# A change to a kernel

A Trainium2 kernel in raw Bass. Each change is traced through the code before it is run; then its result is given, and at the end why.

## The inputs

From the reference program:

~~~python
D_MODEL = 2048
BATCH = 1
SEQ = 256
DEPTH = 1
N_HEADS = 8
HEAD_DIM = 128
ATTN_DIM = N_HEADS * HEAD_DIM
IDX_HEADS = 16
IDX_DIM = 64
TOPK_MAX = 256
Q_BLOCK = 128
NUM_BUCKETS = 32
MAX_DISTANCE = 128
CONV_CH = 1024
CONV_WIDTH = 31
D_FF = 5632
FFN_RES_WEIGHT = 0.5
EPS = 1e-6
IN_SPLITS = (ATTN_DIM,
             ATTN_DIM,
             ATTN_DIM,
             IDX_HEADS * IDX_DIM,
             IDX_DIM,
             IDX_HEADS,
             2 * CONV_CH,
             2 * D_MODEL)
IN_DIM = int(sum(IN_SPLITS))
IN_OFFSETS = tuple(int(o) for o in np.cumsum(IN_SPLITS)[:-1])
kernel_name = "hybrid_dsa_conformer_gated_macaron"
_drawn_inputs = setup_inputs
def setup_inputs(seed: int = 0) -> dict:
    key = jax.random.key(seed)
    ks = iter(jax.random.split(key, 32))
    f32 = jnp.float32
    def w(shape, fan_in):
        return jax.random.normal(next(ks), (DEPTH,) + shape, f32) * fan_in ** -0.5
    def gain(n):
        return 1.0 + 0.05 * jax.random.normal(next(ks), (DEPTH, n), f32)
    def small(n, s=0.02):
        return s * jax.random.normal(next(ks), (DEPTH, n), f32)
    x = jax.random.normal(next(ks), (BATCH, SEQ, D_MODEL), f32)
    rel_bias = 0.5 * jax.random.normal(next(ks), (NUM_BUCKETS, N_HEADS), f32)
    return {
        "x": x,
        "rel_bias": rel_bias,
        "ffn1_pre_g": gain(D_MODEL),
        "ffn1_wg": w((D_MODEL, D_FF), D_MODEL),
        "ffn1_wu": w((D_MODEL, D_FF), D_MODEL),
        "ffn1_wd": w((D_FF, D_MODEL), D_FF),
        "ffn1_post_g": gain(D_MODEL),
        "mix_pre_g": gain(D_MODEL),
        "w_in": w((D_MODEL, IN_DIM), D_MODEL),
        "b_gate": small(2 * D_MODEL, 0.1),
        "w_o": w((ATTN_DIM, D_MODEL), ATTN_DIM),
        "conv_dw": w((CONV_WIDTH, CONV_CH), CONV_WIDTH),
        "conv_dw_b": small(CONV_CH),
        "conv_ln_g": gain(CONV_CH),
        "conv_ln_b": small(CONV_CH),
        "w_pw2": w((CONV_CH, D_MODEL), CONV_CH),
        "w_out": w((D_MODEL, D_MODEL), D_MODEL),
        "mix_post_g": gain(D_MODEL),
        "ffn2_pre_g": gain(D_MODEL),
        "ffn2_wg": w((D_MODEL, D_FF), D_MODEL),
        "ffn2_wu": w((D_MODEL, D_FF), D_MODEL),
        "ffn2_wd": w((D_FF, D_MODEL), D_FF),
        "ffn2_post_g": gain(D_MODEL),
    }
def setup_inputs(seed=0):
    import zlib
    import numpy as np
    out = dict(_drawn_inputs(seed))
    spreads = {}
    factors = {'conv_ln_b': 4.273, 'ffn2_post_g': 3.581}
    for name, (base, spread) in spreads.items():
        noise = np.random.default_rng([zlib.crc32(name.encode()), seed]).standard_normal(out[name].shape)
        drawn = base * np.exp(spread * noise) if base else spread * noise
        out[name] = __import__('jax').numpy.asarray(drawn.astype(out[name].dtype))
    for name, factor in factors.items():
        out[name] = (out[name] * factor).astype(out[name].dtype)
    return out
~~~

## The kernel

This version passes the check below. Parts that the changes do not touch are left out, as marked.

~~~python
import numpy as np
import concourse.bass as bass
from concourse import mybir
from contextlib import ExitStack
P = 128
D = 2048
SEQ = 256
TT = SEQ // P
KT = D // P
FF = 5632
FT = FF // P
CW = 512
EPS = 1e-6
HEADS, HD = 8, 128
IH, IDIM = 16, 64
CONV = 1024
CT = CONV // P
TAPS = 31
PAD = TAPS - 1
TOPK = 64
BUCKETS = 32
RING = 4
SK = 2
BLK = D // CW
KB = CW // P
NH = 2 * BLK
HW = CW // 2
# ... lines 28 to 38 left out
UP_CHUNKS = FF // CW
UP_SLABS = 2 * KT // SK
DOWN_SLABS = FT // SK
FFN_LEFT = [2, 2]
FFN_SLABS = UP_CHUNKS * UP_SLABS + BLK * DOWN_SLABS
def mix_chunks():
    plan = [("a0", 8, 0), ("gt0", 8, 1), ("kiwi", 4, None), ("a1", 8, 0), ("gt1", 8, 1)]
    plan += [(f"qk{i}", 8, i % 2) for i in range(6)]
    plan += [(f"v{i}", 8, i) for i in range(2)]
    plan += [(f"gc{i}", 8, i % 2) for i in range(BLK)]
# ... lines 49 to 55 stand in the diff
        at += slabs
        if buf is not None:
            freed[buf] += 1
    return table, at, freed
MIX, MIX_END, MIX_FREED = mix_chunks()
SEVEN = (1, 3, 5, 6)
SUMMED = UP_CHUNKS - 1
DOWN_SEVEN = (9, 11, 13, 15, 17, 19)
PLAIN = [q for q in range(DOWN_SLABS) if q not in DOWN_SEVEN]
FRONT = PLAIN[:1] + [q for two in zip(PLAIN[1:], DOWN_SEVEN) for q in two]
REST = [q for q in PLAIN if q not in FRONT]
HALF_SLABS = 2 * DOWN_SLABS
REST2, REST3 = HALF_SLABS + 2 * len(FRONT), HALF_SLABS + 2 * len(FRONT) + len(REST)
CONVERT = {0: (0,), 1: (1,), 2: (2,), 3: (3, 4), 4: (5,), 5: (6,), 6: (7,), 7: (8,), 8: (9,), 10: (10,)}
# ... lines 70 to 75 stand in the diff
M1, M5, M6, M7 = range(4)
C11, C21, C12, C22 = range(4)
S5, S6, S3, S7 = range(4)
P_SUM, R_SUM, Z_SUM = range(3)
def build(nc, x, rel_bias, f1_wg, f1_wu, f1_wd, f1_post, w_in, b_gate, w_o, conv_dw,
          w_pw2, w_out, mix_post, f2_wg, f2_wu, f2_wd, f2_post,
# ... lines 82 to 85 left out
    with ctx:
        at = [nc.sbuf_base + (-nc.sbuf_base) % 64]
        WORD = 2048
        def sb(name, shape, dt=f32, over=None):
            size = 4 * int(np.prod(shape[1:]))
            size += -size % 32
            off = at[0] if over is None else over
            if over is None:
                at[0] += size
            return nc.alloc_sbuf_tensor_at(name, shape, dt, offset=off), off
        ident, _ = sb("ident", [P, P])
        mean_w, _ = sb("mean_w", [P, P])
        vec, _ = sb("vec", [P, 80])
        fsq, _ = sb("fsq", [P, TT, BLK])
        stat, _ = sb("stat", [P, 56])
        minus_half, _ = sb("minus_half", [P, 1])
        at[0] += -at[0] % WORD
        wsum, _ = sb("wsum", [P, 3, CW])
        wsum_hi, _ = sb("wsum_hi", [P, 3, CW], f32r)
        res, _ = sb("res", [P, TT, D])
        act_hi, o_act = sb("act_hi", [P, NH, TT, 2, P], f32r)
        act_lo, _ = sb("act_lo", [P, NH, TT, 2, P], f32r)
        fout, _ = sb("fout", [P, NH, TT, HW], over=o_act)
        raw, _ = sb("raw", [P, RING, SK * CW])
        whi, _ = sb("whi", [P, RING, SK * CW], f32r)
        wlo, _ = sb("wlo", [P, RING, SK * CW], f32r)
# ... lines 112 to 114 left out
        h_f, _ = sb("h_f", [P, FT, SEQ], over=o_hlo)
        gpost, o_gpost = sb("gpost", [P, D])
# ... lines 117 to 119 left out
        junk, _ = sb("junk", [P, D], over=o_nat)
        bgate, o_bgate = sb("bgate", [P, 2, CW])
        assert o_bgate == o_sg + 4 * TT * CW
        comb, _ = sb("comb", [P, 4, CW], over=o_sg)
        down_wsum_lo, _ = sb("down_wsum_lo", [P, 3, CW], f32r, over=o_nat - 4 * CW)
        o_dsum = o_act + 4 * TT * 2 * CW
        down_hi, _ = sb("down_hi", [P, len(DOWN_SEVEN), 4, P], f32r, over=o_dsum)
        o_dlo = o_dsum + 16 * P * len(DOWN_SEVEN)
        down_lo, _ = sb("down_lo", [P, len(DOWN_SEVEN), 4, P], f32r, over=o_dlo)
        down_sum, _ = sb("down_sum", [P, len(DOWN_SEVEN), 4, P], over=o_dlo)
        assert o_dlo + 16 * P * len(DOWN_SEVEN) <= o_act + 8 * KT * SEQ
        small, _ = sb("small", [P, TT, NSMALL])
        dwt, _ = sb("dwt", [P, CT, TAPS])
        assert at[0] <= nc.sbuf_usable_end, at[0]
        x_t, _ = sb("x_t", [P, NH, TT, 2, P], over=h_end - 4 * KT * SEQ)
        at[0] = o_h
        asum_hi, _ = sb("asum_hi", [P, len(SEVEN), 4, P], f32r)
        asum_lo, o_asum_lo = sb("asum_lo", [P, len(SEVEN), 4, P], f32r)
        asum, _ = sb("asum", [P, len(SEVEN), 4, P], over=o_asum_lo)
        afull, _ = sb("afull", [P, TT, 2, P])
        wsum_lo, _ = sb("wsum_lo", [P, 3, CW], f32r)
        raw_deep, _ = sb("raw_deep", [P, DEEP - RING, SK * CW])
        assert at[0] <= o_hlo, at[0]
        at[0] = o_h
        conv_in, o_cin = sb("conv_in", [P, CT, PAD + SEQ])
        at[0] += -at[0] % 512
        conv_out, o_cout = sb("conv_out", [P, CT, SEQ])
        qi_t, o_qi = sb("qi_t", [P, IH // 2, SEQ])
        ki_t, _ = sb("ki_t", [P, 2, SEQ])
        q_t, o_q = sb("q_t", [P, HEADS, SEQ])
        k_t, _ = sb("k_t", [P, HEADS, SEQ])
        v_n, _ = sb("v_n", [P, TT, HEADS * HD])
        bias, _ = sb("bias", [P, HEADS, SPAN])
        gconv, o_gconv = sb("gconv", [P, BLK, TT, CW])
        score, o_score = sb("score", [P, SPAN])
        work, o_work = sb("work", [P, SPAN])
        addmask, _ = sb("addmask", [P, SPAN])
        p_t, o_pt = sb("p_t", [P, 2, SPAN])
        rel_rows, _ = sb("rel_rows", [HEADS, RELS])
        assert at[0] <= h_end, at[0]
        squares, _ = sb("squares", [P, CT, SEQ], over=o_cin)
        conv_hi, _ = sb("conv_hi", [P, CT, SEQ], f32r, over=o_cin)
        conv_lo, _ = sb("conv_lo", [P, CT, SEQ], f32r, over=o_cout)
        attn_hi, _ = sb("attn_hi", [P, HEADS, SEQ], f32r, over=o_qi)
# ... lines 164 to 169 stand in the diff
        chan, _ = sb("chan", [P, 2, SEQ], over=o_pt + 4 * SEQ)
        ki_pad, _ = sb("ki_pad", [P, TT, 2, P], over=o_pt)
        small_t, _ = sb("small_t", [NSMALL, SEQ], over=o_pt + 4 * TT * 2 * P)
        dw_rows, _ = sb("dw_rows", [TAPS, CONV], over=o_gconv)
        onehot, _ = sb("onehot", [BUCKETS, RELS + 1], over=o_gconv + 4096)
        relb, _ = sb("relb", [BUCKETS, HEADS], over=o_gconv + 4096 + 4 * (RELS + 1))
        banks = ctx.enter_context(nc.psum_tensor("banks", [P, 8, CW], f32))
        acc = banks[:].rearrange("p (b t) n -> p b t n", t=TT)
        msc = banks[:, 4:8, :]
        blocks = msc.rearrange("p b (c t) -> p (b c) t", t=SEQ)
# ... lines 180 to 184 left out
        def k_tile(operand, kt, t):
            if operand is act_hi or operand is act_lo:
                return operand[:, kt // 2, t, kt % 2, :]
            return operand[:, kt, t * P:(t + 1) * P]
        def sem(name):
            return ctx.enter_context(nc.semaphore(name))
        raw_full = [sem(f"raw_full{i}") for i in range(DEEP)]
        hi_ready, lo_ready, mm_done = sem("hi_ready"), sem("lo_ready"), sem("mm_done")
        acc_free = [sem("acc_free0"), sem("acc_free1"), sem("acc_free2")]
        x_full = [sem(f"x_full{b}") for b in range(BLK)]
        xt_full = [sem(f"xt_full{h}") for h in range(NH)]
        first_tile = sem("first_tile")
        consts_ready, vec_loaded = sem("consts_ready"), sem("vec_loaded")
        res_ready, act_psum, acthi_ready, actlo_ready = sem("res_ready"), sem("act_psum"), sem("acthi_ready"), sem("actlo_ready")
        squared, tile0_done = sem("squared"), sem("tile0_done")
        ssq_ready, root_asked, root_ready = sem("ssq_ready"), sem("root_asked"), sem("root_ready")
        h_psum, hf_ready, hhi_ready, hlo_ready = sem("h_psum"), sem("hf_ready"), sem("hhi_ready"), sem("hlo_ready")
        asum_ready, asumhi_ready, asumlo_ready = sem("asum_ready"), sem("asumhi_ready"), sem("asumlo_ready")
        wsum_ready, wsumhi_ready, wsumlo_ready, wsum_used = (
# ... lines 204 to 209 stand in the diff
        dve_step = sem("dve_step")
        zeros_ready, mixrows_full = sem("zeros_ready"), sem("mixrows_full")
        tr_psum, tr_evicted = sem("tr_psum"), sem("tr_evicted")
        kiwi_evicted = sem("kiwi_evicted")
        glu_ready = sem("glu_ready")
        bias_out, bias_full = sem("bias_out"), sem("bias_full")
        conv_tap = sem("conv_tap")
        ln_psum, ln_centred, ln_squares, ln_scaled, convf_ready, convhi_ready, convlo_ready = (
            sem("ln_psum"), sem("ln_centred"), sem("ln_squares"), sem("ln_scaled"), sem("convf_ready"),
            sem("convhi_ready"), sem("convlo_ready"))
        ln_var, ln_std = sem("ln_var"), sem("ln_std")
        chan_summed = sem("chan_summed")
        dots_ready, relu_ready, score_added, score_masked, sel_ready, mask_ready = (
            sem("dots_ready"), sem("relu_ready"), sem("score_added"), sem("score_masked"),
            sem("sel_ready"), sem("mask_ready"))
        logit_psum, max_ready, exp_ready, prob_ready, pt_psum, pt_ready, pv_psum, athi_ready, atlo_ready = (
            sem("logit_psum"), sem("max_ready"), sem("exp_ready"), sem("prob_ready"), sem("pt_psum"),
            sem("pt_ready"), sem("pv_psum"), sem("athi_ready"), sem("atlo_ready"))
        bgate_full, gate_ready = [sem("bgate_full0"), sem("bgate_full1")], sem("gate_ready")
        mixed_ready, mixed_psum, mixhi_ready, mixlo_ready = sem("mixed_ready"), sem("mixed_psum"), sem("mixhi_ready"), sem("mixlo_ready")
# ... lines 230 to 236 left out
        PRE = [0, KT, 2 * KT]
        DWB, LNG, LNB = 3 * KT, 3 * KT + CT, 3 * KT + 2 * CT
        NVEC = 3 * KT + 3 * CT
        RSTD, RPOST, TMP, MX, NMX, RSUM, RINV, MAX8 = 0, 2, 4, 8, 12, 16, 20, 32
        ffn_base = [0, MIX_END]
        freed0 = [[0, 0], MIX_FREED]
        LAST = [(FFN_SLABS, 1, BLK - 1), (MIX_END, MIX["out3"][2], BLK - 1), (MIX_END + FFN_SLABS, 1, BLK - 1)]
# ... lines 244 to 254 stand in the diff
                one(2 * k, 0)
                one(2 * k + 1, 1)
            one(SUMMED, 0)
        def raw_slot(j, deep):
            s = j % DEEP if deep else j % RING
            return (raw[:, s, :] if s < RING else raw_deep[:, s - RING, :]), raw_full[s]
        def loads_in_up(f, c, j):
            before = UP_LOADS * f if j % DEEP >= RING else (MIX_END // RING - UP_LOADS) * f
            return before + UP_SLABS // DEEP * c + j // DEEP + 1
        def loads_behind_up(f, n):
            return n // RING + 1 - UP_LOADS * (f + 1)
        w_up = [(f1_wg, f1_wu), (f2_wg, f2_wu)]
        w_down = [f1_wd, f2_wd]
        def rows(w):
            return w.rearrange("(k p) n -> p k n", p=P)
        def slot_view(t, slot, kts, width):
            return t[:, slot, 0:kts * width].rearrange("p (k n) -> p k n", n=width)
        block = ctx.enter_context(nc.Block())
        @block.sync
        def _(sp):
            def load(j, src, slabs_done, kts=SK, width=CW, deep=False):
                if slabs_done is not None:
                    sp.wait_ge(lo_ready, slabs_done)
                dst, full = raw_slot(j, deep)
                sp.dma_start(dst[:, 0:kts * width].rearrange("p (k n) -> p k n", n=width), src).then_inc(full, 16)
# ... lines 280 to 287 left out
            def ffn(f):
# ... lines 289 to 311 left out
                plan = [(o, q) for q in range(DOWN_SLABS) for o in (0, 1)]
# ... lines 313 to 316 left out
            def chunk(name, w, col, width=CW, kts=SK):
                n0, slabs, _, _ = MIX[name]
                for j in range(slabs):
                    load(j, rows(w)[:, j * kts:(j + 1) * kts, col:col + width], n0 + j - RING + 1, kts, width)
# ... lines 321 to 324 left out
            chunk("a1", w_in, GLU_AT + CW)
            chunk("gt1", w_in, GLU_AT + CONV + CW)
            for i, col in enumerate((QI_AT, QI_AT + CW, Q_AT, Q_AT + CW, K_AT, K_AT + CW)):
                chunk(f"qk{i}", w_in, col)
            for i in range(2):
                chunk(f"v{i}", w_in, V_AT + i * CW)
            for i in range(BLK):
                chunk(f"gc{i}", w_in, GATE_AT + D + i * CW)
            for i in range(BLK):
                chunk(f"pw{i}", w_pw2, i * CW)
# ... lines 335 to 342 stand in the diff
            for t, a, b in stores:
                sp.wait_ge(res_ready, 2 * (NH + TILED) + (b if t == 0 else NH + 1 + LAST_ADDS.index((a, b))))
                sp.dma_start(ov[:, t, a * HW:b * HW], res[:, t, a * HW:b * HW]).then_inc(stored, 16)
            sp.wait_ge(stored, 16 * len(stores))
        @block.gpsimd
        def _(pool):
# ... lines 349 to 353 left out
            def load_gpost(g):
                pool.dma_start(gpost[:], g.rearrange("(o n) -> o n", o=1).to_broadcast([P, D])).then_inc(gpost_full, 16)
# ... lines 356 to 418 left out
        def _(act):
# ... lines 420 to 422 left out
            def hi(j, done, loads, first=False, kts=SK, width=CW, deep=False):
                src, full = raw_slot(j, deep)
                act.wait_ge(full, 16 * loads)
                if not first:
                    act.wait_ge(mm_done, done)
                elif j == 0:
                    nc.scalar.activation(whi[:, 0, 0:CW], raw[:, 0, 0:CW], ACT.Copy).then_inc(first_tile, 1)
                    nc.scalar.activation(whi[:, 0, CW:SK * CW], raw[:, 0, CW:SK * CW], ACT.Copy).then_inc(hi_ready, 1)
                    return
                nc.scalar.activation(whi[:, j % RING, 0:kts * width], src[:, 0:kts * width],
                                     ACT.Copy).then_inc(hi_ready, 1)
# ... lines 434 to 446 left out
            def row_squares(p, t):
# ... lines 448 to 454 left out
                nc.scalar.activation(junk[:], res[:, t, :], ACT.Square,
                                     accum_out=stat[:, TMP + t:TMP + t + 1]).then_inc(ssq_ready, 1)
# ... lines 457 to 502 left out
            def down_squares(done, buf, o):
                for t in range(TT):
                    chunk_squares(done, buf, o, t)
            def ffn(f):
# ... lines 507 to 543 left out
                def summed(c, group):
                    first = isinstance(c, int) and c == 1
                    def hi_at(j):
                        hi(j, base + UP_SLABS * c + j - RING + 1, loads_in_up(f, c, j), deep=True)
                    for q in range(UP_SLABS // 2):
                        seven = seven_before(f, c, SEVEN.index(q)) if q in SEVEN else None
# ... lines 550 to 571 left out
                def quad(half, n, q):
                    if q in DOWN_SEVEN:
                        seven = down_seven(f, half, DOWN_SEVEN.index(q))
# ... lines 575 to 586 left out
                def squares_of(o, first):
                    act.wait_ge(gained, 3 * f + o + 1)
                    for t in range(TT):
                        nc.scalar.activation(comb[:, first + t, :], comb[:, first + t, :], ACT.Square,
                                             accum_out=fsq[:, t, o:o + 1]).then_inc(squared, 1)
# ... lines 592 to 627 left out
            def span(name, a, b):
                for j in range(a, b):
                    hi_in(name, j)
            def produced(name):
                n0, slabs, buf, _ = MIX[name]
# ... lines 633 to 652 left out
            def half(i):
# ... lines 654 to 775 left out
            def exponentials(k):
                if k < HEADS:
                    lg, s = logit[k % 2], k % 2 * 2
                    act.wait_ge(max_ready, k + 1)
                    nc.scalar.activation(lg[:, 0:SEQ], lg[:, 0:SEQ], ACT.Exp, bias=stat[:, NMX + s:NMX + s + 1],
                                         accum_out=stat[:, RSUM + s:RSUM + s + 1])
                    nc.scalar.activation(lg[:, SEQ:SPAN], lg[:, SEQ:SPAN], ACT.Exp, bias=stat[:, NMX + s + 1:NMX + s + 2],
                                         accum_out=stat[:, RSUM + s + 1:RSUM + s + 2]).then_inc(exp_ready, 1)
# ... lines 784 to 791 left out
            for i in range(BLK):
                span(f"wo{i}", 0, 4)
                nxt = f"ga{i + 1}" if i < BLK - 1 else "out0"
                span(nxt, 0, 2)
                sigmoid_gate(f"ga{i}", sg[:])
                span(nxt, 2, 8)
                act.wait_ge(mixed_psum, i + 1)
# ... lines 799 to 808 stand in the diff
        def _(dve):
            steps = [0]
            def link(ins):
                steps[0] += 1
                ins.then_inc(dve_step, 1)
                dve.wait_ge(dve_step, steps[0])
            def lo(j, ready, kts=SK, width=CW, deep=False):
                dve.wait_ge(hi_ready, ready)
                n = kts * width
                nc.vector.tensor_tensor(wlo[:, j % RING, 0:n], raw_slot(j, deep)[0][:, 0:n], whi[:, j % RING, 0:n],
                                        ALU.subtract).then_inc(lo_ready, 1)
            roots = [0]
            def ask_root(dst, src, scale, eps):
                roots[0] += 1
                nc.vector.tensor_scalar(dst, src, scale, eps, ALU.mult, ALU.add).then_inc(root_asked, 1)
# ... lines 824 to 863 left out
            def act_lo_half(p, h, a=0, b=TT):
                dve.wait_ge(acthi_ready, half_count(p, h, b - 1))
                for k in range(2):
                    kt = 2 * h + k
                    src = x_t[:, h, a:b, k, :] if p == 0 else block_tiles(kt % NH, a, b)
                    ins = nc.vector.scalar_tensor_tensor(out=act_lo[:, h, a:b, k, :], in0=src,
# ... lines 870 to 876 left out
            def start_phase(p, lo_at):
                add = add_half if p else lambda h: None
# ... lines 879 to 937 left out
            def times_gain(sub, buf, o):
                for t in range(TT):
                    ins = gain_tile(sub, buf, o, t)
                ins.then_inc(acc_free[buf], 1)
            def ffn(f):
                base, p = ffn_base[f], 2 * f
                def act_sums(i):
# ... lines 945 to 948 left out
                    a11, a12, a21, a22 = (afull[:, t, k, :] for t in range(TT) for k in range(2))
# ... lines 950 to 956 left out
                def hidden_of_first():
                    dve.wait_ge(mm_done, base + UP_SLABS)
                    dve.wait_ge(acc_free[0], freed0[f][0] + 1)
                    for t in range(TT):
                        ins = nc.vector.scalar_tensor_tensor(out=nat[:, t, :], in0=acc[:, 1, t, :], scalar=stat[:, RSTD + t:RSTD + t + 1],
                                                             in1=sg[:, t, :], op0=ALU.mult, op1=ALU.mult)
                    ins.then_inc(acc_free[1], 1)
                def hidden(c):
                    dve.wait_ge(silu_ready, SUMMED * f + c)
                    dve.wait_ge(h_psum, UP_CHUNKS * f + c)
                    for t in range(TT):
                        ins = nc.vector.scalar_tensor_tensor(out=nat[:, t, :], in0=comb[:, C12 + t, :], scalar=stat[:, RSTD + t:RSTD + t + 1],
                                                             in1=comb[:, C11 + t, :], op0=ALU.mult, op1=ALU.mult)
                    ins.then_inc(hidden_ready, 1)
                def weight_sums(seven, loads, j, opens, deep=False):
                    if not opens:
                        dve.wait_ge(wsumlo_ready, seven)
                    halves = []
                    for n in j, j + 1:
                        slab, full = raw_slot(n, deep)
                        dve.wait_ge(full, 16 * loads)
                        halves += slab[:, 0:CW], slab[:, CW:2 * CW]
                    b11, b21, b12, b22 = halves
                    nc.vector.tensor_tensor(wsum[:, P_SUM, :], b11, b12, ALU.add).then_inc(wsum_ready, 1)
                    dve.wait_ge(wsum_ready, 4 * seven + 1)
                    nc.vector.tensor_tensor(wsum[:, R_SUM, :], wsum[:, P_SUM, :], b22, ALU.add).then_inc(wsum_ready, 1)
                    nc.vector.tensor_tensor(b12, b12, b22, ALU.add).then_inc(wsum_ready, 1)
                    dve.wait_ge(wsum_ready, 4 * seven + 2)
                    nc.vector.tensor_tensor(wsum[:, Z_SUM, :], wsum[:, R_SUM, :], b21, ALU.add).then_inc(wsum_ready, 1)
                def weight_sums_lo(seven, low=wsum_lo):
                    dve.wait_ge(wsumhi_ready, seven + 1)
# ... lines 988 to 994 stand in the diff
                    dve.wait_ge(combined, combined_count(f, c, 2))
                    nc.vector.tensor_tensor(comb[:, C12:C22 + 1, :], comb[:, C22:C22 + 1, :].to_broadcast([P, 2, CW]),
                                            comb[:, C12:C11:-1, :], ALU.subtract).then_inc(combined, 2)
                def combine_last(c, group, done):
                    dve.wait_ge(mm_done, done)
                    dve.wait_ge(combined, combined_count(f, c, 4))
                    nc.vector.tensor_tensor(comb[:], comb[:], banks[:, 4 * group:4 * group + 4, :], ALU.add).then_inc(combined, 1)
                def summed(c, group):
                    first = isinstance(c, int) and c == 1
                    n0 = base + UP_SLABS * c
                    for q in range(UP_SLABS // 2):
                        seven = seven_before(f, c, SEVEN.index(q)) if q in SEVEN else None
# ... lines 1007 to 1032 left out
                def hidden_sums(c):
                    i, q = DOWN_SEVEN.index(2 * c + 1), 2 * c + 1
                    a11, a12, a21, a22 = (h_f[:, 2 * q + k, t * P:(t + 1) * P] for t in range(TT) for k in range(2))
# ... lines 1036 to 1059 left out
                def quad(half, n, q, between=None):
                    if q in DOWN_SEVEN:
                        seven = down_seven(f, half, DOWN_SEVEN.index(q))
# ... lines 1063 to 1106 left out
            def lo_in(name, j, kts=SK, width=CW):
                lo(j, MIX[name][0] + j + 1, kts, width)
            taps = [0]
            def conv(n):
                for s in range(taps[0], min(taps[0] + n, CT * TAPS)):
# ... lines 1112 to 1117 left out
                    else:
                        dve.wait_ge(conv_tap, s - 1)
                        ins = nc.vector.scalar_tensor_tensor(out=dst, in0=src, scalar=dwt[:, c, w:w + 1], in1=dst,
# ... lines 1121 to 1123 left out
            def produced(name):
                n0, slabs, buf, _ = MIX[name]
# ... lines 1126 to 1139 left out
            def gate_bias(name, g, dst):
                buf = produced(name)
                dve.wait_ge(bgate_full[g % 2], 16 * (g // 2 + 1))
                for t in range(TT):
                    ins = nc.vector.scalar_tensor_tensor(out=dst[:, t, :], in0=acc[:, buf, t, :], scalar=stat[:, RSTD + t:RSTD + t + 1],
                                                         in1=bgate[:, g % 2, :], op0=ALU.mult, op1=ALU.add)
                ins.then_inc(acc_free[buf], 1)
            def add_scores(u):
                t, n, at0 = (1, SEQ, 0) if u % 2 == 0 else (0, P, SEQ)
                dve.wait_ge(relu_ready, u + 1)
                for a, dst in ((0, score), (1, work)):
# ... lines 1151 to 1154 left out
                    else:
                        dve.wait_ge(score_added, 2 * (u - 2) + a + 1)
                        ins = nc.vector.scalar_tensor_tensor(out=d, in0=src, scalar=w, in1=d, op0=ALU.mult, op1=ALU.add)
# ... lines 1158 to 1169 left out
            def attend(k):
# ... lines 1171 to 1182 left out
                if k < HEADS:
# ... lines 1184 to 1189 left out
                    for i, a, n in ((0, 0, SEQ), (1, SEQ, P)):
                        ins = nc.vector.tensor_tensor_reduce(out=lg[:, a:a + n], in0=lg[:, a:a + n], in1=addmask[:, a:a + n],
                                                             scale=1.0, scalar=2 * TAKEN, op0=ALU.add, op1=ALU.max,
                                                             accum_out=stat[:, MX + s + i:MX + s + i + 1])
# ... lines 1194 to 1273 left out
            nc.vector.tensor_scalar(addmask[:], addmask[:], MASKED, None, ALU.mult).then_inc(sel_ready, 1)
            dve.wait_ge(bias_full, 32 * HEADS)
            def gate_conv(i):
                buf = produced(f"pw{i}")
                dve.wait_ge(gate_ready, i + 1)
                nc.vector.tensor_tensor(gconv[:, i], gconv[:, i], acc[:, buf], ALU.mult).then_inc(acc_free[buf], 1)
            for g in range(24):
                lo_in(f"pw{g // 4}" if g < 16 else "ga0", g % 4 if g < 16 else g - 16)
                if g == 3:
                    gate_bias("gc3", 3, gconv[:, 3])
                    dve.wait_ge(mask_ready, 1)
                if g % 4 == 3 and 7 <= g < 20:
# ... lines 1286 to 1291 stand in the diff
                gate_bias(f"ga{i}", BLK + i, sg)
                nxt = f"ga{i + 1}" if i < BLK - 1 else "out0"
                for j in range(8):
                    lo_in(nxt, j)
                    if j == 3:
                        buf = produced(f"wo{i}")
                        dve.wait_ge(gate_ready, BLK + i + 1)
                        nc.vector.tensor_tensor(sg[:], sg[:], acc[:, buf], ALU.mult).then_inc(acc_free[buf], 1)
                        dve.wait_ge(acc_free[buf], MIX[f"wo{i}"][3] + 1)
                        if i:
# ... lines 1302 to 1316 stand in the diff
                    last_add(2, 1)
                    last_gain(2)
                finish(2, t)
                dve.wait_ge(root_ready, roots[0])
                for a, b in LAST_ADDS if t else [(h, h + 2) for h in range(0, NH, 2)]:
                    add_tile(a, t, b).then_inc(res_ready, 1 if t else 2)
        @block.tensor
        def _(pe):
            def mm(o, a, b, **kw):
                return nc.tensor.matmul(o, a, b, **kw)
            def slab_tile(t, j, ready, buf, hi_, lo_, first, last, kts=SK, width=CW):
                pe.wait_ge(lo_ready, ready)
# ... lines 1329 to 1336 left out
            def slab(j, ready, buf, hi_, lo_, first, last, kts=SK, width=CW, opening=False):
                vh, vl = slot_view(whi, j % RING, kts, width), slot_view(wlo, j % RING, kts, width)
                for k in range(kts):
                    kt = first + k
                    o = [acc[:, buf, t, 0:width] for t in range(TT)]
                    if opening and k == 0:
                        pe.wait_ge(first_tile, 1)
                    elif k == opening:
                        pe.wait_ge(hi_ready, ready)
                    for t in range(TT):
                        mm(o[t], k_tile(hi_, kt, t), vh[:, k, :], start=kt == 0, stop=False)
                    for t in range(TT):
                        mm(o[t], k_tile(lo_, kt, t), vh[:, k, :], start=False, stop=False)
                    if k == 0:
                        pe.wait_ge(lo_ready, ready)
                    for t in range(TT):
                        ins = mm(o[t], k_tile(hi_, kt, t), vl[:, k, :], start=False, stop=kt == last)
                ins.then_inc(mm_done, 1)
# ... lines 1355 to 1375 left out
            def start_phase(p, args_of):
# ... lines 1377 to 1380 left out
                else:
# ... lines 1382 to 1389 left out
                    for j in range(TILED):
                        pe.wait_ge(actlo_ready, half_count(p, j, 1))
                        slab_tile(1, *args_of(j)).then_inc(mm_done, 1)
                        if j < 2:
                            act_half(p, 3 + j)
                for j in range(TILED, NH):
                    pe.wait_ge(actlo_ready, half_count(p, j))
# ... lines 1397 to 1402 stand in the diff
                    def args_of(j):
                        return j, base + j + 1, j // 8, act_hi, act_lo, (j % 8) * SK, KT - 1
                    for m in range(2):
                        if f:
                            pe.wait_ge(acc_free[m], freed0[f][m])
                        if m == 0:
                            start_phase(p, args_of)
# ... lines 1410 to 1449 stand in the diff
                    for q in range(UP_SLABS // 2):
                        if q in SEVEN:
                            i = SEVEN.index(q)
                            if i == 0 and first:
                                for m in range(2):
                                    pe.wait_ge(acc_free[m], freed0[f][m] + 1)
                                pe.wait_ge(asumlo_ready, ASUMS * f + len(SEVEN))
                            elif i == 0:
                                pe.wait_ge(combined, combined_count(f, c - 1, 5))
                            acts = [[t[:, q, m, k, :] for t in (act_hi, act_lo)] for m, k in ((0, 0), (0, 1), (1, 1))]
# ... lines 1460 to 1480 left out
                def quad(half, n, q):
                    if q in DOWN_SEVEN:
                        i = DOWN_SEVEN.index(q)
                        acts = [[k_tile(t, 2 * q + k, m) for t in (h_hi, h_lo)] for m, k in ((0, 0), (0, 1), (1, 1))]
# ... lines 1485 to 1509 left out
                def args_of(j):
                    n = REST3 + len(REST) - RING + j
                    return n, down0 + n + 1, 1, h_hi, h_lo, REST[j - RING] * SK, FT - 1
                last_slabs(p + 1, args_of)
            def slabs(name, a, b, hi_=act_hi, lo_=act_lo, kts=SK, width=CW):
                n0, count, buf, freed = MIX[name]
                if a == 0:
                    pe.wait_ge(acc_free[buf], freed)
                def args_of(j):
                    return j, n0 + j + 1, buf, hi_, lo_, j * kts, count * kts - 1, kts, width
                ahead = RING if name == f"out{BLK - 1}" else 0
# ... lines 1521 to 1526 stand in the diff
                    pe.wait_ge(tr_evicted, i - 1)
                emit(KB * (i % 2)).then_inc(tr_psum, 1)
            def tr_nat(i):
                tr(i, lambda b0: transposed(nat[:], b0, KB))
            def tr_dw(b0):
# ... lines 1532 to 1591 left out
            n0 = MIX["kiwi"][0]
# ... lines 1593 to 1650 left out
            for i in range(BLK):
                slabs(f"wo{i}", 0, 4, attn_hi, attn_lo)
                for j in range(8):
                    if i < BLK - 1:
                        slabs(f"ga{i + 1}", j, j + 1)
                    else:
                        if j == 6:
                            pe.wait_ge(mixlo_ready, BLK)
                        slabs("out0", j, j + 1, mix_hi, mix_lo)
                    if j == 3:
                        pe.wait_ge(mixed_ready, i + 1)
# ... lines 1662 to 1669 stand in the diff
        "ffn2_wg", "ffn2_wu", "ffn2_wd", "ffn2_post_g"]
_COLUMNS = ["ffn1_pre_g", "mix_pre_g", "ffn2_pre_g", "conv_dw_b", "conv_ln_g", "conv_ln_b"]
def x_tiles(x):
    return np.ascontiguousarray(x.reshape(TT, P, NH, 2, P).transpose(4, 2, 0, 3, 1))
def columns(inputs):
    return np.ascontiguousarray(np.concatenate([np.asarray(inputs[n]).reshape(-1, P).T for n in _COLUMNS], axis=1))
# ... lines 1676 to 1702 left out
~~~

## The check

Each version is built for the chip and then run in the instruction-level simulator with its race detector on. The run must end, and the outputs must be finite and agree with the reference within bounds. A version can fail by a data race, a semaphore race, a deadlock, NaN or inf, wrong values, a read of memory that it has not written, or a refusal by the build. The simulator fills memory that was never written with NaN and refuses most reads of bytes that still belong to an earlier tile. The race detector takes semaphore waits and drains, with what follows from them, as order. Queue order serves between TensorE's matmuls and transposes, except in the row-tile case below; on another engine it does not order a compute instruction's write after an earlier compute instruction's read, whatever the distance. It also counts as data races, when nothing orders them, two engines on one PSUM bank and 32-partition quadrant, reads included; two matmuls from different row tiles of one tiling mode into one bank and quadrant; and two Pool instructions in which different Q7 cores both read or both write the same 16 partitions, the cores being counted from each operand's start partition. A wait on an engine's compute instruction covers its earlier compute instructions. Most reads of SBUF or PSUM bytes last written under another tensor's name are refused, padding included.

## Change 1, to the kernel above

~~~diff
--- before.py
+++ after.py
@@ -49,7 +49,7 @@
     plan += [(f"pw{i}", 4, i % 2) for i in range(BLK)]
     for i in range(BLK):
         plan += [(f"ga{i}", 8, 0), (f"wo{i}", 4, 1)]
-    plan += [(f"out{i}", 8, i % 2) for i in range(BLK)]
+    plan += [("out0", 8, 0), ("out1", 8, None), ("out2", 8, None), ("out3", 8, 1)]
     at, freed, table = FFN_SLABS, list(FFN_LEFT), {}
     for name, slabs, buf in plan:
         table[name] = (at, slabs, buf, None if buf is None else freed[buf])
@@ -70,6 +70,9 @@
 SEVENS = len(SEVEN) * SUMMED + 2 * len(DOWN_SEVEN)
 ASUMS = len(SEVEN) + len(DOWN_SEVEN)
 COMBINES = SUMMED + 2
+OUT_SEVEN = (1, 3, 5)
+OUT_SUMMED = SEVENS
+OUT_COMBINED = 5 * COMBINES - 1
 SCRATCH = 2048
 DEEP = 2 * RING
 UP_LOADS = UP_CHUNKS * UP_SLABS // DEEP
@@ -164,6 +167,11 @@
         attn_lo, _ = sb("attn_lo", [P, HEADS, SEQ], f32r, over=o_gpost)
         mix_hi, _ = sb("mix_hi", [P, KT, SEQ], f32r, over=o_q)
         mix_lo, _ = sb("mix_lo", [P, KT, SEQ], f32r, over=o_q + KT * SEQ * 4)
+        out_hi, _ = sb("out_hi", [P, len(OUT_SEVEN), 4, P], f32r, over=o_cin)
+        out_lo, o_olo = sb("out_lo", [P, len(OUT_SEVEN), 4, P], f32r, over=o_cin + 16 * P * len(OUT_SEVEN))
+        out_sum, _ = sb("out_sum", [P, len(OUT_SEVEN), 4, P], over=o_olo)
+        out_wsum_lo, _ = sb("out_wsum_lo", [P, 3, CW], f32r, over=o_gconv)
+        assert o_olo + 16 * P * len(OUT_SEVEN) <= o_qi
         relu_d, _ = sb("relu_d", [P, 2, 2 * SEQ], over=o_sg)
         logit = [sb("logit0", [P, SPAN], over=o_score)[0], sb("logit1", [P, SPAN], over=o_work)[0]]
         ln_rstd, _ = sb("ln_rstd", [P, 1, SEQ], over=o_pt)
@@ -204,6 +212,8 @@
             sem("wsum_ready"), sem("wsumhi_ready"), sem("wsumlo_ready"), sem("wsum_used"))
         outer_copied, combined, silu_ready, hidden_ready = (
             sem("outer_copied"), sem("combined"), sem("silu_ready"), sem("hidden_ready"))
+        outsum_ready, outhi_ready, outlo_ready, out_gained = (
+            sem("outsum_ready"), sem("outhi_ready"), sem("outlo_ready"), sem("out_gained"))
         last_added, gained = sem("last_added"), sem("gained")
         gpost_full = sem("gpost_full")
         stored = sem("stored")
@@ -244,11 +254,11 @@
         LAST_ADDS = [(0, 2), (2, 4), (4, 6), (6, 7), (7, 8)]
         LEFT = [FFN_LEFT, MIX_FREED, [n + m for n, m in zip(MIX_FREED, FFN_LEFT)]]
         def seven_before(f, c, i=0):
-            return SEVENS * f + len(SEVEN) * (c - 1) + i
+            return (SEVENS + len(OUT_SEVEN)) * f + len(SEVEN) * (c - 1) + i
         def down_seven(f, half, i=0):
-            return SEVENS * f + len(SEVEN) * SUMMED + len(DOWN_SEVEN) * half + i
+            return (SEVENS + len(OUT_SEVEN)) * f + len(SEVEN) * SUMMED + len(DOWN_SEVEN) * half + i
         def combined_count(f, c, n):
-            return (5 * COMBINES - 1) * f + 5 * (c - 1) + n
+            return (OUT_COMBINED + 5) * f + 5 * (c - 1) + n
         def summed_chunks(loop, one):
             one(1, 1)
             with loop(1, SUMMED // 2) as k:
@@ -335,8 +345,10 @@
             for i in range(BLK):
                 chunk(f"ga{i}", w_in, GATE_AT + i * CW)
                 chunk(f"wo{i}", w_o, i * CW)
-            for i in range(BLK):
-                chunk(f"out{i}", w_out, i * CW)
+            chunk("out0", w_out, 0)
+            for j in range(2 * KT // SK):
+                load(j, rows(w_out)[:, j // 2 * SK:j // 2 * SK + SK, bass.ts(1 + j % 2, CW)], MIX["out1"][0] + j - RING + 1)
+            chunk("out3", w_out, (BLK - 1) * CW)
             ffn(1)
             ov = out.rearrange("(t p) n -> p t n", p=P)
             stores = [(0, 0, 4), (0, 4, 8)] + [(1, *halves) for halves in LAST_ADDS]
@@ -799,10 +811,39 @@
                 if i == 0:
                     act.wait_ge(pv_psum, HEADS)
                 nc.scalar.activation(mix_hi[:, KB * i:KB * i + KB, :], half(i), ACT.Copy).then_inc(mixhi_ready, 1)
-            for i in range(1, BLK):
-                span(f"out{i}", 0, 4)
-                down_squares(MIX[f"out{i}"][0], MIX[f"out{i - 1}"][2], i - 1)
-                span(f"out{i}", 4, 8)
+                for k, q in enumerate(OUT_SEVEN):
+                    if q // 2 == i:
+                        act.wait_ge(outsum_ready, k + 1)
+                        nc.scalar.activation(out_hi[:, k], out_sum[:, k], ACT.Copy).then_inc(outhi_ready, 1)
+            def hi_out(j):
+                n = MIX["out1"][0] + j
+                hi(j, n - RING + 1, loads_behind_up(0, n))
+            def out_squares(o, first):
+                act.wait_ge(out_gained, o)
+                for t in range(TT):
+                    nc.scalar.activation(comb[:, first + t, :], comb[:, first + t, :], ACT.Square,
+                                         accum_out=fsq[:, t, o:o + 1]).then_inc(squared, 1)
+            for q in range(KT // SK):
+                seven = OUT_SUMMED + OUT_SEVEN.index(q) if q in OUT_SEVEN else None
+                hi_out(2 * q)
+                if q in OUT_SEVEN:
+                    act.wait_ge(wsum_ready, 4 * seven + 3)
+                hi_out(2 * q + 1)
+                if q in OUT_SEVEN:
+                    act.wait_ge(wsum_ready, 4 * seven + 4)
+                    act.wait_ge(wsum_used, seven)
+                    nc.scalar.activation(wsum_hi[:], wsum[:], ACT.Copy).then_inc(wsumhi_ready, 1)
+                if q == 0:
+                    down_squares(MIX["out1"][0], MIX["out0"][2], 0)
+                if q == OUT_SEVEN[-1] + 1:
+                    act.wait_ge(wsum_used, OUT_SUMMED + len(OUT_SEVEN))
+                    nc.scalar.activation(comb[:, C11, :], banks[:, M1, :], ACT.Copy)
+                    nc.scalar.activation(comb[:, C22, :], banks[:, M5, :], ACT.Copy).then_inc(outer_copied, 1)
+            span("out3", 0, 4)
+            out_squares(1, C11)
+            span("out3", 4, 6)
+            out_squares(2, C12)
+            span("out3", 6, 8)
             ffn(1)
             down_squares(*LAST[2])
         @block.vector
@@ -988,7 +1029,7 @@
                     nc.vector.tensor_tensor(low[:], wsum[:], wsum_hi[:], ALU.subtract).then_inc(wsumlo_ready, 1)
                 def combine(c, group):
                     b = 4 * (1 - group)
-                    dve.wait_ge(outer_copied, COMBINES * f + c)
+                    dve.wait_ge(outer_copied, (COMBINES + 1) * f + c)
                     nc.vector.tensor_tensor(comb[:, C12, :], comb[:, C11, :], banks[:, b + M6, :], ALU.add).then_inc(combined, 1)
                     dve.wait_ge(combined, combined_count(f, c, 1))
                     nc.vector.tensor_tensor(comb[:, C21, :], comb[:, C12, :], banks[:, b + M7, :], ALU.add).then_inc(combined, 1)
@@ -1286,6 +1327,13 @@
                     gate_conv(g // 4 - 1)
                 if g % 2 == 1 and g >= 3:
                     attend((g - 3) // 2)
+            def out_sums(k, block):
+                a11, a12, a21, a22 = (blocks[:, block + n, t * P:(t + 1) * P] for t in range(TT) for n in range(2))
+                link(nc.vector.tensor_copy(out_sum[:, k, S3, :], a21))
+                link(nc.vector.tensor_tensor(out_sum[:, k, S5, :], out_sum[:, k, S3, :], a22, ALU.subtract))
+                nc.vector.tensor_tensor(out_sum[:, k, S7, :], a11, out_sum[:, k, S3, :], ALU.subtract)
+                link(nc.vector.tensor_tensor(out_sum[:, k, S6, :], out_sum[:, k, S5, :], a11, ALU.subtract))
+                nc.vector.tensor_tensor(out_sum[:, k, S3, :], out_sum[:, k, S6, :], a12, ALU.add).then_inc(outsum_ready, 1)
             for i in range(BLK):
                 for j in range(4):
                     lo_in(f"wo{i}", j)
@@ -1302,15 +1350,68 @@
                             dve.wait_ge(mixed_psum, i)
                         nc.vector.tensor_tensor(nat[:], sg[:], gconv[:, i], ALU.add).then_inc(mixed_ready, 1)
                     if j == 7:
+                        dve.wait_ge(mixed_psum, i + 1)
+                        for k, q in enumerate(OUT_SEVEN):
+                            if q // 2 == i:
+                                out_sums(k, KB * (i % 2) + 2 * (q % 2))
                         dve.wait_ge(mixhi_ready, i + 1)
                         nc.vector.tensor_tensor(mix_lo[:, KB * i:KB * i + KB, :], blocks[:, KB * (i % 2):KB * (i % 2) + KB, :],
                                                 mix_hi[:, KB * i:KB * i + KB, :], ALU.subtract).then_inc(mixlo_ready, 1)
+                        for k, q in enumerate(OUT_SEVEN):
+                            if q // 2 == i:
+                                dve.wait_ge(outhi_ready, k + 1)
+                                nc.vector.tensor_tensor(out_lo[:, k], out_sum[:, k], out_hi[:, k],
+                                                        ALU.subtract).then_inc(outlo_ready, 1)
             dve.wait_ge(gpost_full, 32)
-            for i in range(1, BLK):
-                for j in range(8):
-                    lo_in(f"out{i}", j)
-                    if j == 3:
-                        times_gain(1, MIX[f"out{i - 1}"][2], i - 1)
+            def out_weight_sums(seven, loads, j):
+                dve.wait_ge(wsumlo_ready, seven)
+                dve.wait_ge(raw_full[j % RING], 16 * loads)
+                dve.wait_ge(raw_full[(j + 1) % RING], 16 * loads)
+                b11, b21, b12, b22 = (raw[:, (j + u) % RING, k * CW:(k + 1) * CW] for u in range(2) for k in range(2))
+                nc.vector.tensor_tensor(wsum[:, P_SUM, :], b11, b12, ALU.add).then_inc(wsum_ready, 1)
+                dve.wait_ge(wsum_ready, 4 * seven + 1)
+                nc.vector.tensor_tensor(wsum[:, R_SUM, :], wsum[:, P_SUM, :], b22, ALU.add).then_inc(wsum_ready, 1)
+                nc.vector.tensor_tensor(b12, b12, b22, ALU.add).then_inc(wsum_ready, 1)
+                dve.wait_ge(wsum_ready, 4 * seven + 2)
+                nc.vector.tensor_tensor(wsum[:, Z_SUM, :], wsum[:, R_SUM, :], b21, ALU.add).then_inc(wsum_ready, 1)
+            def out_combine():
+                dve.wait_ge(outer_copied, COMBINES + 1)
+                nc.vector.tensor_tensor(comb[:, C12, :], comb[:, C11, :], banks[:, M6, :], ALU.add).then_inc(combined, 1)
+                dve.wait_ge(combined, OUT_COMBINED + 1)
+                nc.vector.tensor_tensor(comb[:, C21, :], comb[:, C12, :], banks[:, M7, :], ALU.add).then_inc(combined, 1)
+                dve.wait_ge(combined, OUT_COMBINED + 2)
+                nc.vector.tensor_tensor(comb[:, C12:C22 + 1, :], comb[:, C22:C22 + 1, :].to_broadcast([P, 2, CW]),
+                                        comb[:, C12:C11:-1, :], ALU.subtract).then_inc(combined, 2)
+            def out_gain(o, first):
+                dve.wait_ge(combined, OUT_COMBINED + 5)
+                nc.vector.tensor_tensor(fout[:, 2 * o:2 * o + 2].rearrange("p h t n -> p t h n"),
+                                        comb[:, first:first + TT, :].rearrange("p t (h n) -> p t h n", n=HW),
+                                        gpost[:, o * CW:(o + 1) * CW].rearrange("p (u h n) -> p u h n", u=1, n=HW)
+                                        .to_broadcast([P, TT, 2, HW]), ALU.mult).then_inc(out_gained, 1)
+            n0 = MIX["out1"][0]
+            for q in range(KT // SK):
+                seven = OUT_SUMMED + OUT_SEVEN.index(q) if q in OUT_SEVEN else None
+                if q in OUT_SEVEN:
+                    out_weight_sums(seven, loads_behind_up(0, n0 + 2 * q), 2 * q)
+                for j in 2 * q, 2 * q + 1:
+                    lo(j, n0 + j + 1)
+                if q in OUT_SEVEN:
+                    dve.wait_ge(wsumhi_ready, seven + 1)
+                    nc.vector.tensor_tensor(out_wsum_lo[:], wsum[:], wsum_hi[:], ALU.subtract).then_inc(wsumlo_ready, 1)
+                if q == 0:
+                    times_gain(1, MIX["out0"][2], 0)
+                if q == OUT_SEVEN[-1] + 1:
+                    out_combine()
+            for j in range(8):
+                lo_in("out3", j)
+                if j == 0:
+                    dve.wait_ge(mm_done, MIX["out3"][0])
+                    dve.wait_ge(combined, OUT_COMBINED + 4)
+                    nc.vector.tensor_tensor(comb[:], comb[:], banks[:, 4:8, :], ALU.add).then_inc(combined, 1)
+                if j == 1:
+                    out_gain(1, C11)
+                if j == 2:
+                    out_gain(2, C12)
             ffn(1)
             for t in range(TT):
                 if t:
@@ -1397,6 +1498,40 @@
                     slab(*args_of(j))
                     if p and j < 6:
                         act_half(p, j + 2)
+            def seven_products(seven, ready, g, group, opens, closes, acts, sums, low):
+                u, b = g + 1, 1 - group
+                a11, a12, a22 = acts
+                a3, a5, a6, a7 = ([t[:, n, :] for t in sums] for n in (S3, S5, S6, S7))
+                b11, b21, b12q, b22 = ([t[:, s, k * CW:(k + 1) * CW] for t in (whi, wlo)]
+                                       for s, k in ((g, 0), (g, 1), (u, 0), (u, 1)))
+                bp, br, bz = ([t[:, n, :] for t in (wsum_hi, low)] for n in (P_SUM, R_SUM, Z_SUM))
+                m1, m5, m6, m7 = (banks[:, 4 * b + n, :] for n in (M1, M5, M6, M7))
+                m2, m4, m3 = (banks[:, 4 * group + n, :] for n in (C11, C21, C12))
+                def high(o, x, w, opens=False):
+                    mm(o, x[0], w[0], start=opens, stop=False)
+                    mm(o, x[1], w[0], start=False, stop=False)
+                def low_pass(o, x, w, closes=False):
+                    return mm(o, x[0], w[1], start=False, stop=closes)
+                pe.wait_ge(hi_ready, ready)
+                high(m1, a11, b11, opens)
+                high(m2, a12, b21)
+                pe.wait_ge(lo_ready, ready)
+                low_pass(m1, a11, b11, closes)
+                low_pass(m2, a12, b21).then_inc(mm_done, 1)
+                pe.wait_ge(hi_ready, ready + 1)
+                high(m3, a3, b22)
+                high(m7, a7, b12q, opens)
+                pe.wait_ge(lo_ready, ready + 1)
+                low_pass(m3, a3, b22)
+                low_pass(m7, a7, b12q, closes).then_inc(mm_done, 1)
+                pe.wait_ge(wsumhi_ready, seven + 1)
+                high(m5, a5, bp, opens)
+                high(m6, a6, br, opens)
+                high(m4, a22, bz)
+                pe.wait_ge(wsumlo_ready, seven + 1)
+                low_pass(m5, a5, bp, closes)
+                low_pass(m6, a6, br, closes)
+                low_pass(m4, a22, bz).then_inc(wsum_used, 1)
             def ffn(f):
                 base, p = ffn_base[f], 2 * f
                 def up0():
@@ -1410,40 +1545,6 @@
                             continue
                         for j in range(8, 16):
                             slab(*args_of(j))
-                def seven_products(seven, ready, g, group, opens, closes, acts, sums, low):
-                    u, b = g + 1, 1 - group
-                    a11, a12, a22 = acts
-                    a3, a5, a6, a7 = ([t[:, n, :] for t in sums] for n in (S3, S5, S6, S7))
-                    b11, b21, b12q, b22 = ([t[:, s, k * CW:(k + 1) * CW] for t in (whi, wlo)]
-                                           for s, k in ((g, 0), (g, 1), (u, 0), (u, 1)))
-                    bp, br, bz = ([t[:, n, :] for t in (wsum_hi, low)] for n in (P_SUM, R_SUM, Z_SUM))
-                    m1, m5, m6, m7 = (banks[:, 4 * b + n, :] for n in (M1, M5, M6, M7))
-                    m2, m4, m3 = (banks[:, 4 * group + n, :] for n in (C11, C21, C12))
-                    def high(o, x, w, opens=False):
-                        mm(o, x[0], w[0], start=opens, stop=False)
-                        mm(o, x[1], w[0], start=False, stop=False)
-                    def low_pass(o, x, w, closes=False):
-                        return mm(o, x[0], w[1], start=False, stop=closes)
-                    pe.wait_ge(hi_ready, ready)
-                    high(m1, a11, b11, opens)
-                    high(m2, a12, b21)
-                    pe.wait_ge(lo_ready, ready)
-                    low_pass(m1, a11, b11, closes)
-                    low_pass(m2, a12, b21).then_inc(mm_done, 1)
-                    pe.wait_ge(hi_ready, ready + 1)
-                    high(m3, a3, b22)
-                    high(m7, a7, b12q, opens)
-                    pe.wait_ge(lo_ready, ready + 1)
-                    low_pass(m3, a3, b22)
-                    low_pass(m7, a7, b12q, closes).then_inc(mm_done, 1)
-                    pe.wait_ge(wsumhi_ready, seven + 1)
-                    high(m5, a5, bp, opens)
-                    high(m6, a6, br, opens)
-                    high(m4, a22, bz)
-                    pe.wait_ge(wsumlo_ready, seven + 1)
-                    low_pass(m5, a5, bp, closes)
-                    low_pass(m6, a6, br, closes)
-                    low_pass(m4, a22, bz).then_inc(wsum_used, 1)
                 def summed(c, group):
                     first = isinstance(c, int) and c == 1
                     n0 = base + UP_SLABS * c
@@ -1521,6 +1622,7 @@
                 for j in range(a, b - ahead):
                     slab(*args_of(j))
                 if ahead:
+                    pe.wait_ge(combined, OUT_COMBINED + 5)
                     last_slabs(2, lambda j: args_of(count - RING + j))
             def tr(i, emit):
                 if i >= 2:
@@ -1662,8 +1764,22 @@
                         if i >= 2:
                             pe.wait_ge(mixlo_ready, i - 1)
                         transposed(nat[:], KB * (i % 2), KB).then_inc(mixed_psum, 1)
-            for i in range(1, BLK):
-                slabs(f"out{i}", 0, 8, mix_hi, mix_lo)
+            n0 = MIX["out1"][0]
+            for q in range(KT // SK):
+                if q in OUT_SEVEN:
+                    i = OUT_SEVEN.index(q)
+                    if i == 0:
+                        pe.wait_ge(acc_free[0], MIX["out0"][3] + 1)
+                        pe.wait_ge(acc_free[1], MIX["out3"][3])
+                    pe.wait_ge(outlo_ready, i + 1)
+                    acts = [[k_tile(t, 2 * q + k, m) for t in (mix_hi, mix_lo)] for m, k in ((0, 0), (0, 1), (1, 1))]
+                    seven_products(OUT_SUMMED + i, n0 + 2 * q + 1, 2 * q % RING, 1, i == 0, i == len(OUT_SEVEN) - 1,
+                                   acts, [out_hi[:, i], out_lo[:, i]], out_wsum_lo)
+                else:
+                    for j in 2 * q, 2 * q + 1:
+                        slab(j, n0 + j + 1, 2 + j % 2, mix_hi, mix_lo, SK * q, KT - 1)
+            pe.wait_ge(combined, OUT_COMBINED + 4)
+            slabs("out3", 0, 8, mix_hi, mix_lo)
             ffn(1)
 _INS = ["x", "rel_bias", "ffn1_wg", "ffn1_wu", "ffn1_wd", "ffn1_post_g", "w_in",
         "b_gate", "w_o", "conv_dw", "w_pw2", "w_out", "mix_post_g",
~~~

### Trace

1. The diff, in order.
 - `mix_chunks`: out1 and out2 lose their buffer (None); out0 keeps 0, out3 takes 1.
 - Constants `OUT_SEVEN`, `OUT_SUMMED = SEVENS`, `OUT_COMBINED = 5*COMBINES-1`.
 - New tensors out_hi, out_lo and out_sum over conv_in, and out_wsum_lo over gconv; four new semaphores.
 - Offsets per `f`: seven +3, combined +6 in total, outer_copied +1.
 - SP: out1/out2 slabs interleaved by k pair.
 - ACT: out_hi copies, `hi_out`, wsum_hi copies, comb copies, `out_squares`.
 - DVE: `out_sums`, out_lo, weight sums, combine, final add, gains.
 - PE: `seven_products` hoisted, a wait before the last slabs, a new out1/out2 loop.

2. Slab counts. out1 and out2 still hold 16 slabs. `load(j, rows(w_out)[:, j//2*SK : +SK, ts(1+j%2, CW)], n0+j-RING+1)` gives j=0: k 0-1, columns 512-1023 (out1); j=1: the same k, out2; j=15: k 14-15, out2. In `seven_products` the first slab gives b11 (k=2q) and b21 (k=2q+1) for out1, the second b12 and b22 for out2. The passing code has the same meaning. MIX offsets are multiples of 4 (all chunks have 4 or 8 slabs, and FFN_SLABS = 11*16*2 + 4*22 is one too), so `2*q % RING` is the ring slot of n0+2q and `raw[:, (j+u) % RING]` agrees.

3. Buffer frees. Buffer 0: out0 only; buffer 1: out3 only, after wo3. `freed` therefore counts one fewer on each side. Increments: old out0..out2 gave times_gain to buffers 0,1,0; now only `times_gain(1, 0, 0)`. LAST[1] uses MIX["out3"][2] = 1 as before. MIX_FREED counts out3's own release, which the unchanged `ffn(1)` start gives. Consistent.

4. Banks. group=1 gives b=0: m1,m5,m6,m7 in banks 0-3; m2,m4,m3 in banks 4+C11, 4+C21, 4+C12. C11,C21,C12,C22 = 0,1,2,3. So bank 4 C11, 5 C21, 6 C12, 7 C22. Plain slabs use buffer 2+j%2: out1 tiles t=0,1 in banks 4,5, and out2 in 6,7, matching C11,C21,C12,C22. q=0 opens them with `start=kt==0`, kt=0, whole bank each. They were last used as `blocks` for mixed transposes; KB*(i%2)=4 blocks of 256 columns, so two banks per i. Does the q=0 matmul start in banks 4-7 before DVE has read blocks for i=3? out0 at j==6 waits `mixlo_ready >= BLK`, PE order follows, and DVE's out_sums precede mix_lo in DVE order. ACT's copy is covered by mixhi_ready, which DVE waited for. Closed.

5. Banks 0-3. i==0 (q=1) waits acc_free[0] ≥ out0's freed+1, after times_gain; ACT's squares of out0 read those banks too. Does the release cover them? `chunk_squares`, which `down_squares(done, buf, o)` calls, and `gain_tile` are left out, but the old code relied on the same release before out2 wrote buffer 0, so ACT must precede the gain. DVE at q==0 places times_gain after lo(0), lo(1), and ACT places down_squares after hi_out(1); PE has out0 finished before q=0. No cycle.

6. q=1 on DVE: `wsumlo_ready >= seven`. seven = SEVENS = total after f=0, met once the prior ones finish. raw_full wait 16*loads_behind_up(0, n0+2q); both slabs lie in one quartet since n0+2q is even and n0 divisible by 4, so one count serves. wsum_ready bases on 4*seven, four increments per seven: P, R, b12, Z. `wsum_ready >= 4*seven+1` after P; then R and the in-place b12 write. The wait of 4*seven+2 lets Z start after R. ACT waits 4*seven+3 before hi of the second slab: is the third increment certainly b12's? Increments come from one engine in order and a wait covers earlier ones. hi_out(2q+1) converts b12+b22 in the first half. P read b12 before the write; DVE waits for P first. R reads b22 only with wsum. Good. ACT's hi_out(2q) reads slab 2q only.
 - The write to wsum[P] for the next seven must follow ACT's wsum_hi copy and wsum_lo's subtract: wsumlo_ready ≥ seven covers both.
 - PE's reads of wsum_hi: ACT waits wsum_used ≥ seven. DVE's write of out_wsum_lo follows wsumhi_ready ≥ seven+1, which ACT gave after wsum_used ≥ seven. Closed.

7. DVE order at q=1: weight sums, then lo(2), waiting hi_ready; ACT hi_out(2) waits mm_done n-RING+1; PE must have consumed slab n0-2 (out0's). lo(3) waits ACT's hi(3), after wsum_ready 4*seven+3, already given. Reload: SP waits lo_ready ≥ n0+j-RING+1; lo of slab 2q follows P, R and Z on DVE, and Z reads b21 of slab 2q. The wait on lo covers them. Closed.

8. mm_done: seven_products gives two increments, the first after m1,m2. The second-slab increment follows m7. b21 and b11 are read only in the first part. Counts hold: two per q.

9. out_hi/out_lo/out_sum over o_cin. Size 3*4*128*4 = 6144 bytes each, 12288 total; conv_in is 8*286*4 = 9152, aligned, then conv_out 8192 follows: o_qi about o_cin+17408. The assert holds. Are conv_hi (o_cin, 8192 bytes) and conv_lo (o_cout, 8192) still in use when out_sums writes? The pw matmuls use conv_hi/lo and finish before wo0. out_sums(0) occurs at i=0 (q=1) after `mixed_psum ≥ 1`, a PE increment after wo0 and later than pw3. So PE reads are ordered. attn_hi at o_qi lies outside. Reads under out_sum by DVE: S3 written first and linked, S5 linked, S7, S6 linked, S3 rewritten. S7 reads S3 before S3's rewrite; S6's link covers S7. The last op reads S6 and a12. Each op takes one PSUM input: copy a21; S3 with a22; a11 with S3; S5 with a11; S6 with a12. Legal.
 - Names: S3 final = a22-type sum, matching S5 = a21-a22, S6 = S5-a11, S7 = a11-a21, S3 = S6+a12. Feed-forward prints hide the original act_sums, so signs are tested in step 11.

10. out_lo sits at o_olo, with out_sum over it. `out_lo[:, k] = out_sum[:, k] - out_hi[:, k]` in place, same element. out_hi waits outsum_ready; ACT order inside i: mix_hi copy, then out_hi. The later out_sums(k+1) for i=1 (q=3), i=2 (q=5), q//2: 1→0, 3→1, 5→2. Block index KB*(i%2)+2*(q%2): q=1: i=0, kt 2,3 → blocks 2,3. q=3: kt 6,7, i=1 → blocks 6,7. q=5: kt 10,11, i=2 → blocks 2,3. Right. DVE reads banks 4-7 while ACT reads the same bank? At i, ACT's mix_hi copy waits mixed_psum ≥ i+1, and DVE's out_sums also waits only mixed_psum ≥ i+1. Both read blocks of bank pair 4+2(i%2). The printed ACT line is `activation(mix_hi[...], half(i), Copy)` after `act.wait_ge(mixed_psum, i + 1)`, and half(i) must be those same PSUM blocks, since mix_lo subtracts mix_hi from `blocks[:, KB*(i%2):...]`. Nothing orders out_sums against that copy: DVE's mixhi_ready wait comes after out_sums.

11. Is any order implied? ACT waits neither dve_step nor outsum_ready before the mix_hi copy; outsum_ready is waited after it. DVE's last wait before out_sums is mixed_psum. For i=0, blocks 0-3 occupy banks 4-5; blocks 2,3 are bank 5. ACT reads banks 4-5 in one instruction, DVE reads bank 5, all quadrants. The Trainium skill's PSUM page says any two engines on one bank and quadrant collide, ScalarE read with VectorE read included, and the check counts reads. The left-out ACT lines around `half` cannot help unless they wait on DVE's out_sums. This is a bank conflict.

12. Remaining places, briefly. out_wsum_lo over o_gconv: gconv[:,0] was last read by DVE before, and the mixed transposes complete. In the combine, C12 = C22-C21-type subtraction through `comb[:, C12:C11:-1]` gives indexes 2,1, as in the passing code; comb over sg, whose last reader is DVE's nat add, before mixed_psum. Combined counts 1,1,2,1 sum to 5, as the base uses.

13. Weighing. The slot, semaphore and count checks close. The unordered pair of PSUM reads at every i of 0,1,2 remains, present on every schedule since no wait separates them. The forecast is a data race on a PSUM bank between ACT's mix_hi copy and DVE's out_sums.

Verdict before the run: it fails with a data race (chance of passing: 8 in 100).

### Result

The version failed with a data race.

~~~text
PsumBankConflict: PSUM bank conflict (core 0): DVE READ(banks) and the earlier Activation READ(banks) both use PSUM bank 5, partitions 0-31, and nothing orders them: the earlier instruction is Activation instruction #718 and engine DVE is only synchronized with Activation instructions through #717.
Prior Instruction I-3335 : ACT Activation wait:S[pv_psum]>=8 out=[dt.float32r@mix_hi_105_set:[[4096, 128], [1, 1024]]] in=[dt.float32@banks_set+2048:[[4096, 128], [1, 1024]], 0, 1, 0] func=ActivationFunctionType.Copy  update:S[mixhi_ready]++1
Current Instruction I-6825 : DVE TensorCopy wait:S[mixed_psum]>=1 out=[dt.float32@out_sum_109_set+256:[[1536, 128], [1, 128]]] in=[dt.float32@banks_set+2688:[[4096, 128], [1, 128]]]  update:S[dve_step]++1
~~~

## Trying a fix

Steps 10 and 11 found it. Activation #718 is the `mix_hi` copy at offset 2048, banks 4 and 5; DVE's TensorCopy at 2688 is `a21` of block 2, bank 5. The `mixhi_ready` wait must precede `out_sums`; it implies the `mixed_psum` wait, which it replaces.

~~~diff
--- before.py
+++ after.py
@@ -1351,9 +1351,8 @@
                         nc.vector.tensor_tensor(nat[:], sg[:], gconv[:, i], ALU.add).then_inc(mixed_ready, 1)
                     if j == 7:
-                        dve.wait_ge(mixed_psum, i + 1)
+                        dve.wait_ge(mixhi_ready, i + 1)
                         for k, q in enumerate(OUT_SEVEN):
                             if q // 2 == i:
                                 out_sums(k, KB * (i % 2) + 2 * (q % 2))
-                        dve.wait_ge(mixhi_ready, i + 1)
                         nc.vector.tensor_tensor(mix_lo[:, KB * i:KB * i + KB, :], blocks[:, KB * (i % 2):KB * (i % 2) + KB, :],
                                                 mix_hi[:, KB * i:KB * i + KB, :], ALU.subtract).then_inc(mixlo_ready, 1)
~~~

ACT increments `mixhi_ready` on the copy itself, after its `mixed_psum` wait and before its `outsum_ready` wait, so DVE's PSUM reads follow the copy and no cycle forms. No count or space total changes. The `combined`, `mm_done`, buffer-release and seven-product counts agree on recount. The remaining risk is a second fault hidden behind this one, in the reuse of `comb` or `fout` beside left-out lines; that risk is moderate. Chance of passing: 77 in 100.

The patched version passed the check.

The pass confirms that the `mixhi_ready` wait orders the reads at all three uses of `out_sums`, and that the check finds no second fault behind it. The patched version was not run on a chip. It is a cure: the wait removed is implied by the one kept. It gives up only the overlap of `out_sums` with the ACT copy, which the shared bank forbids.

## Why change 1 failed

The deciding rule is that two engines may not access one PSUM bank and quadrant unordered, reads included. It comes from the check and the skill's PSUM page. Before the change, DVE's only read of these blocks here was the `mix_lo` subtract, behind its `mixhi_ready` wait.

A chip would be harmed where the reads overlap: that page measured ScalarE read against VectorE read raising PSUM_COLLISION, mostly with wrong data.

The trace in hindsight. The forecast of failure was right. Steps 10 and 11 decided it; the message settles the doubt about the left-out `half`, and the patched version's pass bears the cause out.

False words elsewhere:
- Step 1, "combined +6 in total": the offset grows from `5*COMBINES-1` to `OUT_COMBINED + 5`, so by 5.
- Step 2, "11*16*2 + 4*22": FFN_SLABS is 11·16 + 4·22 = 264, still divisible by 4.
- Step 9, "signs are tested in step 11": no step tests them.
- Step 12, "C12 = C22-C21-type": the reversed slice gives C12 = C22 - C12 and C22 = C22 - C21.

Step 12 also checks only gconv[:,0], 4096 bytes, though `out_wsum_lo` takes 6144 and reaches into gconv[:,1].

Step 5 rested on left-out lines of `chunk_squares`, which `down_squares` calls, and `gain_tile`.

To carry over. When a change adds an access to a PSUM bank and quadrant that another engine also accesses, check that waits order the two accesses, directly or through other engines, because even two reads of one bank and quadrant conflict.
